# A change to a kernel

A Trainium2 kernel in Tile. Each change is traced through the code before it is run; then its result is given, and at the end why.

## The inputs

From the reference program:

~~~python
D_MODEL = 1024
BATCH = 1
SEQ = 256
DEPTH = 2
HEAD_DIM = 64
ROPE_THETA = 10000.0
RET_HEADS = 4
RET_DK = 64
RET_DV = 64
RET_CHUNK = 128
SWA_Q_HEADS = 6
SWA_KV_HEADS = 2
SWA_WINDOW = 128
SWA_BLOCK = 128
MLA_HEADS = 6
MLA_Q_RANK = 384
MLA_KV_RANK = 256
MLA_NOPE = 64
MLA_ROPE = 32
MLA_V = 64
MLA_BLOCK = 128
RET_W = RET_HEADS * RET_DV
SWA_W = SWA_Q_HEADS * HEAD_DIM
MLA_W = MLA_HEADS * MLA_V
D_MIX = RET_W + SWA_W + MLA_W
IN_SIZES = (
    RET_HEADS * RET_DK,
    RET_HEADS * RET_DK,
    RET_W,
    RET_W,
    SWA_Q_HEADS * HEAD_DIM,
    SWA_KV_HEADS * HEAD_DIM,
    SWA_KV_HEADS * HEAD_DIM,
    MLA_Q_RANK,
    MLA_KV_RANK,
    MLA_ROPE,
)
IN_COLS = sum(IN_SIZES)
N_EXPERTS = 16
N_GROUPS = 4
EXPERTS_PER_GROUP = N_EXPERTS // N_GROUPS
TOP_K = 2
D_EXPERT = 256
DEEPNORM_ALPHA = (2 * DEPTH) ** 0.25
DEEPNORM_BETA = (8 * DEPTH) ** -0.25
LN_EPS = 1e-5
RMS_EPS = 1e-6
NEG_INF = -1e30
DEPTH_2 = 1
N_ATTN_HEADS = 8
ATTN_WIDTH = N_ATTN_HEADS * HEAD_DIM
def setup_inputs(seed=0):
    out = dict(first_inputs(seed))
    for name, value in second_inputs(seed + 1).items():
        if name != "x":
            out[name + "_2"] = value
    return out
def setup_inputs(seed=0):
    import zlib
    import numpy as np
    out = dict(_drawn_inputs(seed))
    spreads = {}
    factors = {'ret_gn_w': 8.0,
     'swa_sinks': 8.0,
     'mla_q_norm_w': 5.343,
     'mla_kv_norm_w': 5.265,
     'norm1_g_2': 4.31,
     'conv_b_2': 6.33,
     'b_rg_2': 38.221,
     'b_ig_2': 32.626,
     'q_norm_g_2': 8.0,
     'k_norm_g_2': 8.0,
     'norm2_g_2': 9.439}
    for name, (base, spread) in spreads.items():
        noise = np.random.default_rng([zlib.crc32(name.encode()), seed]).standard_normal(out[name].shape)
        drawn = base * np.exp(spread * noise) if base else spread * noise
        out[name] = __import__('jax').numpy.asarray(drawn.astype(out[name].dtype))
    for name, factor in factors.items():
        out[name] = (out[name] * factor).astype(out[name].dtype)
    return out
~~~

## The kernel

This version passes the check below. Parts that the changes do not touch are left out, as marked.

~~~python
import math
from contextlib import ExitStack, nullcontext
import numpy as np
import concourse.bass as bass
import concourse.tile as tile
from concourse import mybir
from concourse._compat import with_exitstack
F32 = mybir.dt.float32
F32R = mybir.dt.float32r
BF = mybir.dt.bfloat16
I32 = mybir.dt.int32
AF = mybir.ActivationFunctionType
OP = mybir.AluOpType
AX = mybir.AxisListType
PSUM = bass.MemoryType.PSUM
P = 128
S = 256
D = 1024
KD = 8
DEPTH = 2
ALPHA = (2 * DEPTH) ** 0.25
LN_EPS = 1e-5
RMS_EPS = 1e-6
NEG = -1e30
CAP = 32
NE = 16
LIMIT = CAP
NU, NV, NH = 25, 17, 10
POOL_LO = {("wo", 2): (0, 2, 4, 6)}
HP = 100
DEEP = 2
ZB = "AB"
LOADS = 0
GELU = 1
MOE_U, MOE_V = 25, 7
ORD = 0
BY_TILE = True
ORDER2 = (4, 5, 6, 7, 0, 1, 2, 3)
AHEAD_MIX, AHEAD_MOE, AHEAD_IF, AHEAD_MLP = 12, 24, 10, 7
CST = {}
def _constants():
    cols = []
    def put(name, a):
        a = np.asarray(a, np.float64).reshape(P, -1)
        CST[name] = (sum(c.shape[1] for c in cols), a.shape[1])
        cols.append(a)
    r = np.arange(P)
    put("ident", np.eye(P))
    pos = np.arange(S, dtype=np.float64)
    def ang(d):
        inv = 10000.0 ** (-np.arange(0, d, 2, dtype=np.float64) / d)
        return pos[:, None] * inv[None, :]
    a32 = ang(32)
    c32 = np.concatenate([np.cos(a32), np.cos(a32)], 1)
    s32 = np.concatenate([-np.sin(a32), np.sin(a32)], 1)
    ii, jj = r[:, None], r[None, :]
    put("cos32", c32.reshape(2, P, 32).transpose(1, 0, 2))
    put("sin32", s32.reshape(2, P, 32).transpose(1, 0, 2))
    put("cosT", np.tile(c32.T, (4, 1)))
    put("sinT", np.tile(s32.T, (4, 1)))
    a64 = ang(64).reshape(2, P, 32).transpose(1, 0, 2)
    put("cos64", np.cos(a64))
    put("sin64", np.sin(a64))
    lg = np.log(1.0 - 2.0 ** (-5.0 - np.arange(4, dtype=np.float64)))
    rel = np.arange(S)[None, :] - r[:, None]
    dec = np.stack([np.where(rel >= 0, np.exp(np.maximum(rel, 0) * g), 0.0) * 0.125 for g in lg], 1)
    put("decay", dec)
    put("ntri", np.where(ii >= jj, -1.0, 0.0))
    put("slot", np.tile(np.where(np.arange(CAP) < LIMIT, np.arange(CAP) - 10000.0, 1.0), (P, 1)))
    return np.concatenate(cols, 1).astype(np.float32)
MASKS = ("m_causal", "m_prev", "m_stick", "before")
def _masks():
    r = np.arange(P)
    ii, jj = r[:, None], r[None, :]
    return np.concatenate([np.where(jj > ii, NEG, 0.0), np.where(jj <= ii, NEG, 0.0), np.where(ii >= jj, NEG, 0.0),
                           np.where(ii < jj, 1.0, 0.0)], 1).astype(np.float32)
_constants()
N_CST = sum(n for _, n in CST.values())
@with_exitstack
def tile_hybrid(ctx: ExitStack, tc: tile.TileContext, A, out, taps=None):
    nc = tc.nc
    PE, ACT, DVE, POOL = nc.tensor, nc.scalar, nc.vector, nc.gpsimd
    def pool(name, bufs, **kw):
        return ctx.enter_context(tc.tile_pool(name=name, bufs=bufs, **kw))
    cpool = pool("cpool", 1)
    sp = pool("sp", 1)
    psA = pool("psA", 4, space=PSUM)
    psB = pool("psB", 4, space=PSUM)
    count = [0]
    SIZES = {"u": (1024, NU), "v": (1024, NV), "h": (512, NH)}
    def st(shape, dt, tag, bufs=1):
        count[0] += 1
        name = f"{tag}_{count[0]}"
        if tag not in SIZES:
            return sp.tile(shape, dt, tag=tag, name=name, bufs=bufs)
        n, bufs = SIZES[tag]
        t = sp.tile([P, n], dt, tag=tag, name=name, bufs=bufs)
        dims = shape[1:]
        v = t[:, :math.prod(dims)]
        if len(dims) > 1:
            names = "abcd"[:len(dims)]
            v = v.rearrange(f"p ({' '.join(names)}) -> p {' '.join(names)}", **dict(zip(names, dims)))
        return v
    def bank(which):
        count[0] += 1
        p = psA if which == "A" else psB
        return p.tile([P, 512], F32, tag="ps" + which, name=f"ps{which}_{count[0]}")
    def dma(out_, in_):
        ins = nc.sync.dma_start(out=out_, in_=in_)
        if ORD:
            tc.keep_in_program_order(ins)
        return ins
    def late(ins):
        tc.keep_in_program_order(ins)
    def tap(name, aps):
        if taps and name in taps:
            for n, a in enumerate(aps):
                dma(taps[name][:, n, :], a)
    plan, spare, between, rows2 = [], set(), {}, {}
    def rows(ap, k0, n):
        return ap[k0 * P:(k0 + n) * P, :].rearrange("(j p) c -> p j c", p=P)
    def planned(name, ap, ks):
        k0 = 0
        for u, n in enumerate(ks):
            plan.append(((name, u), rows(ap, k0, n), n, ap.shape[-1]))
            k0 += n
    def plan_quad(l, q, part):
        es = range(4 * q, 4 * q + 4)
        for u in range(4 if part == "g" else 2):
            for e in es:
                if part == "g":
                    ap = rows(A["exp_w_gate_up"][l, e], 2 * u, 2)
                else:
                    ap = rows(A["exp_w_down"][l, e], 0, 2)[:, :, u * 512:u * 512 + 512]
                plan.append(((part, l, e, u), ap, 2, 512))
# ... lines 136 to 165 left out
    def pump(n=None):
        if n is not None:
            ahead[0] = n
        while len(loaded) < min(len(plan), taken[0] + ahead[0]):
            if len(loaded) in between:
                l = between.pop(len(loaded))
                rows2[l] = [bcast_row(A[n][l], D, "v") for n in ("ln2_g", "ln2_b")]
                if l == DEPTH - 1:
                    rows2[l].append(bcast_row(A["norm1_g_2"][0], D, "v"))
                else:
                    load_prm(l + 1)
            _, ap, a, b = plan[len(loaded)]
            t = st([P, a, b], F32, "v" if len(loaded) in spare else "u")
            dma(t, ap)
            loaded.append(t)
    def take(name):
        assert plan[taken[0]][0] == name, (plan[taken[0]][0], name)
        t = loaded[taken[0]] if taken[0] < len(loaded) else None
        taken[0] += 1
        pump()
        if t is None:
            t = loaded[taken[0] - 1]
        loaded[taken[0] - 1] = None
        return t
    ready = {}
    def unit_hi(name):
        raw = take(name)
        _, a, b = raw.shape
        hi, lo = st([P, a, b], F32R, "u"), st([P, a, b], F32R, "u")
        ready[name] = raw, hi, lo
        return ACT.copy(hi, raw)
    def unit_lo(name, eng):
        raw, hi, lo = ready[name]
        eng.tensor_tensor(lo, raw, hi.bitcast(F32), op=OP.subtract)
    def unit(name):
        if name not in ready:
            unit_hi(name)
            unit_lo(name, POOL if name[0] in POOL_LO and name[1] in POOL_LO[name[0]] else DVE)
        _, hi, lo = ready.pop(name)
        return [(hi[:, j, :], lo[:, j, :]) for j in range(hi.shape[1])]
    def units(name, n, prep=None):
        for u in range(n):
            if prep:
                prep(u)
            for w in unit((name, u)):
                yield w
    cst = cpool.tile([P, N_CST], F32, tag="cst", name="cst")
    def cv(name):
        o, n = CST[name]
        return cst[:, o:o + n]
    def load_cst(first, last):
        a, b = CST[first][0], sum(CST[last])
        return dma(cst[:, a:b], A["cst"][:, a:b])
    load_cst("ident", "sin32")
    xT0 = [st([P, 2, S], F32, "h") for _ in range(4)]
    for n in range(4):
# ... lines 222 to 224 left out
    def load_prm(l):
        prms.append(st([P, 384 + 256 + 256 + 12], F32, "v"))
        dma(prms[0][:, :902], A["prm"][l].partition_broadcast(P))
# ... lines 228 to 232 left out
    pump(12)
    ident = cv("ident")
    identB = cpool.tile([P, P], BF, tag="identB", name="identB")
    POOL.tensor_copy(identB, ident)
    masks = {}
    for n, m in enumerate(MASKS):
        masks[m] = cpool.tile([P, P], BF, tag=m, name=m)
        POOL.tensor_copy(masks[m], msk[:, n])
    onesB = cpool.tile([P, P], BF, tag="onesB", name="onesB")
    POOL.memset(onesB, 1.0)
    nones = cpool.tile([P, P], F32, tag="nones", name="nones")
    POOL.memset(nones, -1.0)
    mhalf = cpool.tile([P, 8], F32, tag="mhalf", name="mhalf")
    POOL.memset(mhalf, -0.5)
    krt = cpool.tile([P, 2, P], F32, tag="krt", name="krt")
    POOL.memset(krt, 0.0)
    gpad = cpool.tile([P, 2, 16], F32, tag="gpad", name="gpad")
    vpad = cpool.tile([P, 2, 24], F32, tag="vpad", name="vpad")
# ... lines 251 to 253 left out
    def bcast_row(src, n, tag):
        t = st([P, n], F32, tag)
        dma(t, src.partition_broadcast(P))
        return t
    rw = cpool.tile([P, KD, NE], F32, tag="rw", name="rw")
    rbias = cpool.tile([P, NE], F32, tag="rbias", name="rbias")
    rwg = cpool.tile([P, KD, 2 * DEPTH, NE], F32, tag="rwg", name="rwg")
    lnT = cpool.tile([P, 2, DEPTH, KD], F32, tag="lnT", name="lnT")
    rwb = cpool.tile([P, DEPTH, NE], F32, tag="rwb", name="rwb")
    def late_constants():
        late(load_cst("cos64", "slot"))
        late(dma(rw, A["router_w"].rearrange("(j p) c -> p j c", p=P)))
        late(dma(rbias, A["router_bias"].partition_broadcast(P)))
        late(dma(lnT, A["ln1_t"]))
        POOL.tensor_scalar(rbias, rbias, 0.5, None, op0=OP.add)
        for l in range(DEPTH):
            for n in range(2):
                POOL.tensor_tensor(rwg[:, :, 2 * n + l], rw, lnT[:, n, l, :, None].to_broadcast([P, KD, NE]), op=OP.mult)
    def router_constants():
        ps = bank("B")
        for k in range(KD):
            PE.matmul(ps[:, :4 * NE], nones, rwg[:, k].rearrange("p n e -> p (n e)"), start=k == 0, stop=k == KD - 1)
        pv = ps[:, :4 * NE].rearrange("p (n e) -> p n e", n=4)
        ACT.activation(rwb, pv[:, 2:4], AF.Copy, scale=-1.0)
        DVE.scalar_tensor_tensor(rwg[:, :, 0:2], pv[:, None, 0:2].to_broadcast([P, KD, 2, NE]), 1.0 / D, rwg[:, :, 0:2],
                                 op0=OP.mult, op1=OP.add)
    def rpow(dst, src):
        n = src.shape[-1]
        POOL.tensor_tensor(dst, src, mhalf[:, :n], op=OP.pow)
    def split_out(dst_hi, dst_lo, src):
        ACT.copy(dst_hi, src)
        DVE.tensor_tensor(dst_lo, src, dst_hi.bitcast(F32), op=OP.subtract)
    def transposed(src, i, emit):
        for hf in range(2):
            ps = bank("B")
            for b in range(4):
                k = hf * 4 + b
                PE.transpose(ps[:, b * P:(b + 1) * P], src[:, k * P:(k + 1) * P], ident)
            emit(hf, i, ps.rearrange("p (b t) -> p b t", b=4))
    def new_T():
        t = [(st([P, 4, S], F32R, "v"), st([P, 4, S], F32R, "v")) for _ in range(2)]
        return t, [(t[k // 4][0][:, k % 4, :], t[k // 4][1][:, k % 4, :]) for k in range(KD)]
    def make_xT(src, i, t):
        def emit(hf, i, ps):
            d = (slice(None), slice(None), slice(i * P, (i + 1) * P))
            split_out(t[hf][0][d], t[hf][1][d], ps)
        transposed(src, i, emit)
    def mm3(ps, a, b, first, last, **kw):
        (ah, al), (bh, bl) = a, b
        PE.matmul(ps, ah, bh, start=first, stop=False, **kw)
        PE.matmul(ps, ah, bl, start=False, stop=False, **kw)
        PE.matmul(ps, al, bh, start=False, stop=last, **kw)
    def tk(x, i):
        return x[0][:, i * P:(i + 1) * P], x[1][:, i * P:(i + 1) * P]
    def cl(w, a, b):
        return w[0][:, a:b], w[1][:, a:b]
    def tok_proj(xT, name, nu, n, prep=None, by_tile=False):
        res = [bank("A") for _ in range(2)]
        ws = units(name, nu, prep)
        if by_tile:
            ws = list(ws)
            for i in range(2):
                for k, w in enumerate(ws):
                    mm3(res[i][:, :n], tk(xT[k], i), w, k == 0, k == KD - 1)
        else:
            for k, w in enumerate(ws):
                for i in range(2):
                    mm3(res[i][:, :n], tk(xT[k], i), w, k == 0, k == KD - 1)
        return res
    def chan_proj(xT, name, nu, nf, emit):
        res = [bank("A") for _ in range(nf // 2)]
        kw = dict(skip_group_check=True)
        for k, w in enumerate(units(name, nu)):
            for f in range(nf):
                mm3(res[f // 2][:, (f % 2) * S:(f % 2 + 1) * S], cl(w, f * P, f * P + P), xT[k],
                    k == 0 and f % 2 == 0, k == KD - 1 and f % 2 == 1, **kw)
        for f2, ps in enumerate(res):
            emit(f2, ps.rearrange("p (f t) -> p f t", f=2))
    def out_proj(mixT, name, order, held, region=None, hook=None):
        acc = [[bank("A") for _ in range(2)] for _ in range(2)]
        ws = []
        def go(i, n, w, hfs=(0, 1)):
            for hf in hfs:
                mm3(acc[i][hf], tk(mixT[order[n]], i), cl(w, hf * 512, hf * 512 + 512), n == 0, n == KD - 1)
        for n, w in enumerate(units(name, KD)):
            if n < KD - held:
                go(0, n, w)
                go(1, n, w)
            else:
                ws.append((n, w))
        if hook:
# ... lines 345 to 353 left out
    HALF = [slice(0, 512), slice(512, 1024)]
    def residual(dst, resid, scale, acc, hf):
        c = HALF[hf]
        if scale == 1.0:
            DVE.tensor_tensor(dst[:, c], acc[hf], resid[:, c], op=OP.add)
        else:
            DVE.scalar_tensor_tensor(dst[:, c], resid[:, c], scale, acc[hf], op0=OP.mult, op1=OP.add)
    def ln_scale(bs):
        mv = st([P, 2], F32, "bn_m", 2)
        rs = st([P, 2], F32, "bn_r", 2)
        DVE.bn_aggr(mv, bs)
        POOL.tensor_scalar(rs[:, 0:1], mv[:, 1:2], LN_EPS, None, op0=OP.add)
        rpow(rs[:, 1:2], rs[:, 0:1])
        return mv[:, 0:1], rs[:, 1:2]
    def ln_stats(r):
        bs = st([P, 2, 6], F32, "bn_s", 2)
        for hf in range(2):
            DVE.bn_stats(bs[:, hf, :], r[:, HALF[hf]])
        return ln_scale(bs)
    def rms_scale(r):
        jk = st([P, 1024], F32, "v")
        ss = st([P, 3], F32, "rms_s", 2)
        ACT.activation(jk, r, AF.Square, accum_out=ss[:, 0:1])
        POOL.tensor_scalar(ss[:, 1:2], ss[:, 0:1], 1.0 / D, RMS_EPS, op0=OP.mult, op1=OP.add)
        rpow(ss[:, 2:3], ss[:, 1:2])
        return ss[:, 2:3]
    def rms_apply(r, scale, g):
        o = st([P, D], F32, "v")
        for c in HALF:
            DVE.scalar_tensor_tensor(o[:, c], r[:, c], scale, g[:, c], op0=OP.mult, op1=OP.mult)
        return o
    BLK = (slice(0, 128), slice(128, 384))
    def softmax_p(s, scale, sink):
# ... lines 387 to 390 left out
        for i in range(2):
            DVE.reduce_max(mx[:, i:i + 1], s[:, BLK[i]], axis=AX.X)
        if sink is None:
            DVE.tensor_scalar(nm, mx, -scale, None, op0=OP.mult)
        else:
            DVE.tensor_scalar(nm, mx, -scale, sink[1], op0=OP.mult, op1=OP.min)
        for i in range(2):
            ACT.activation(p[:, BLK[i]], s[:, BLK[i]], AF.Exp, bias=nm[:, i:i + 1], scale=scale,
                           accum_out=sm[:, i:i + 1])
        if sink is not None:
            es = st([P, 2], F32, "sm_e", 4)
            ACT.activation(es, nm, AF.Exp, bias=sink[0])
# ... lines 403 to 407 left out
    def transposed_p(p):
        ps = bank("B")
        pT = st([P, 384], F32, "h")
        for b in range(3):
            PE.transpose(ps[:, b * P:(b + 1) * P], p[:, b * P:(b + 1) * P], ident)
        ACT.copy(pT, ps[:, :384])
        return pT
    def weighted_v(pTs, vs, dst):
        ps = bank("B")
        for blk in range(2):
            for n in range(2):
                r = slice(64 * n, 64 * n + 64)
                if blk == 0:
                    PE.matmul(ps[r, 0:S], vs[n](0), pTs[n][:, 0:S], start=True, stop=False)
                else:
                    PE.matmul(ps[r, P:S], vs[n](1), pTs[n][:, S:384], start=False, stop=True)
        split_out(dst[0], dst[1], ps[:, :S])
    def run_heads(heads):
        ps, pTs = [], []
        for n in range(len(heads) + 1):
            if n < len(heads):
                ps.append(heads[n][0]())
            if n:
                pTs.append(transposed_p(ps[n - 1]))
                if n % 2 == 0:
                    weighted_v(pTs[-2:], [heads[n - 2][1], heads[n - 1][1]], heads[n - 1][2])
    def mix_layer(l, xT, prep=None):
# ... lines 435 to 441 left out
        mv = svm[:, 256:].rearrange("p (i c) -> p i c", i=2)
        with (tc.manual_schedule(engines={ACT.engine, DVE.engine}) if prep else nullcontext()):
            c0 = tok_proj(xT, ("c0", l), 4, 512, prep, BY_TILE and l > 0)
        cn = [st([P, 640], F32, "v") for _ in range(2)]
        ss = [st([P, 6], F32, "ml_s", 2) for _ in range(2)]
        for i in range(2):
# ... lines 448 to 450 left out
            rpow(ss[i][:, 4:5], ss[i][:, 2:3])
            ACT.copy(sv[:, i, :], c0[i][:, 384:512])
            DVE.scalar_tensor_tensor(cn[i][:, :384], c0[i][:, :384], ss[i][:, 4:5], cqg, op0=OP.mult, op1=OP.mult)
        c1 = tok_proj(xT, ("c1", l), 3, 320)
# ... lines 455 to 470 left out
        for dst, d0, k0, n in ((cq, 0, 0, 2), (cq, 2, 2, 1), (ck, 0, 3, 2)):
            ps = bank("B")
            for k in range(n):
                for i in range(2):
                    PE.transpose(ps[:, k * S + i * P:k * S + (i + 1) * P], cn[i][:, (k0 + k) * P:(k0 + k + 1) * P], ident)
            split_out(dst[0][:, d0:d0 + n, :], dst[1][:, d0:d0 + n, :], ps[:, :n * S].rearrange("p (k t) -> p k t", k=n))
        cqT = [(cq[0][:, k, :], cq[1][:, k, :]) for k in range(3)]
# ... lines 478 to 482 left out
        def sq_emit(f2, ps):
            if f2 == 0:
                ACT.copy(sqT[:, 0:2, :], ps)
            else:
                DVE.tensor_copy(skz[0:64, 0, :], ps[0:64, 1, :])
                DVE.tensor_copy(skz[64:128, 1, :], ps[64:128, 1, :])
                ACT.copy(sqT[:, 2, :], ps[:, 0, :])
        chan_proj(xT, ("c4", l), 4, 4, sq_emit)
        mqk = [[st([P, 3, S], F32, "v") for _ in range(2)] for _ in range(2)]
# ... lines 492 to 495 left out
        def nope(dst, cT, ws):
            ps = [bank("A") for _ in range(2)]
            for k, w in enumerate(ws):
                for f in range(3):
                    mm3(ps[f // 2][:, (f % 2) * S:(f % 2 + 1) * S], cl(w, f * P, f * P + P), cT[k],
                        k == 0 and f % 2 == 0, k == len(cT) - 1 and f > 0, **kw)
            for f0, n, p in ((0, 2, ps[0]), (2, 1, ps[1])):
                pv = p[:, :n * S].rearrange("p (f t) -> p f t", f=n)
                ACT.copy(dst[0][0:64, f0:f0 + n, :], pv[0:64])
                DVE.tensor_copy(dst[1][64:128, f0:f0 + n, :], pv[64:128])
        nope(mqk[0], cqT, units(("uqn", l), 2))
# ... lines 507 to 512 left out
        for b in range(2):
            t = st([P, 2, S], F32, "h")
            tb = cv("cosT" if b == 0 else "sinT")
            DVE.tensor_tensor(t[:96], ps2[b][:96].rearrange("p (f t) -> p f t", f=2),
                              tb[:96, None, :].to_broadcast([96, 2, S]), op=OP.mult)
            rp.append(t)
        for h in range(6):
            r = 32 * (h % 3)
            d = 64 if h % 2 == 0 else 32
            DVE.tensor_tensor(mqk[0][h % 2][d:d + 32, h // 2, :], rp[0][r:r + 32, h // 3, :], rp[1][r:r + 32, h // 3, :],
                              op=OP.add)
        wk = list(units(("ukv", l), 2))
        nope(mqk[1], ckT, [cl(w, 0, 384) for w in wk])
        ps = bank("B")
        for i in range(2):
            PE.transpose(ps[:, i * P:(i + 1) * P], krt[:, i, :], ident)
        ACT.copy(mqk[1][0][64:96], ps[64:96, None, :S].to_broadcast([32, 3, S]))
        DVE.tensor_copy(mqk[1][1][32:64], ps[32:64, None, :S].to_broadcast([32, 3, S]))
        for i in range(2):
            ps = bank("A")
            for k in range(2):
                mm3(ps[:, :384], tk(ckT[k], i), cl(wk[k], 384, 768), k == 0, k == 1)
            ACT.copy(mv[:, i, :], ps[:, :384])
        heads = []
        for f in range(3):
            for g in range(2):
                h = 3 * g + f
                def scores(f=f, g=g, h=h):
                    s = bank("B")
                    PE.matmul(s[:, 0:P], sqT[:, f, 0:P], skz[:, g, 0:P], start=True, stop=False)
                    PE.matmul(s[:, 0:P], identB, masks["m_causal"], start=False, stop=True)
                    PE.matmul(s[:, P:384], sqT[:, f, P:S], skz[:, g, :], start=True, stop=False)
                    PE.matmul(s[:, P:S], identB, masks["m_prev"], start=False, stop=False)
                    PE.matmul(s[:, S:384], identB, masks["m_causal"], start=False, stop=True)
                    return softmax_p(s, 0.125, (snk[:, h:h + 1], nsnk[:, h:h + 1]))
                heads.append((scores, lambda j, g=g: sv[:, j, g * 64:(g + 1) * 64], mix[f]))
        for h in range(6):
            def scores(h=h):
                q, k = mqk[0][h % 2][:, h // 2, :], mqk[1][h % 2][:, h // 2, :]
                s = bank("B")
                PE.matmul(s[:, 0:P], q[:, 0:P], k[:, 0:P], start=True, stop=False)
                PE.matmul(s[:, 0:P], identB, masks["m_causal"], start=False, stop=True)
                PE.matmul(s[:, P:384], q[:, P:S], k, start=True, stop=False)
                PE.matmul(s[:, S:384], identB, masks["m_causal"], start=False, stop=True)
                return softmax_p(s, 96.0 ** -0.5, None)
# ... lines 558 to 568 left out
        for i in range(2):
# ... lines 570 to 582 left out
            for b in range(4):
                PE.transpose(ps[:, b * P:(b + 1) * P], rf[:, b * P:(b + 1) * P], ident)
            pb = ps.rearrange("p (b t) -> p b t", b=4)
            ts_ = slice(i * P, (i + 1) * P)
            ACT.copy(rqT[:, :, ts_], pb[:, 0:2, :])
            DVE.tensor_copy(kz[0:64, 0:4:2, ts_], pb[0:64, 2:4, :])
            ACT.copy(kz[64:128, 1:4:2, ts_], pb[64:128, 2:4, :])
        c3 = tok_proj(xT, ("c3", l), 4, 512)
        rvg = st([P, 2, 2, 256], F32, "v")
        rv, rg = rvg[:, 0], rvg[:, 1]
        for i in range(2):
            th = st([P, 256], F32, "h")
            ACT.copy(rv[:, i, :], c3[i][:, 0:256])
            ACT.activation(th, c3[i][:, 256:512], AF.Tanh, scale=0.5)
            DVE.scalar_tensor_tensor(th, th, 1.0, c3[i][:, 256:512], op0=OP.add, op1=OP.mult)
# ... lines 598 to 622 left out
        DVE.reduce_sum(mu, ro8, axis=AX.X)
# ... lines 624 to 626 left out
        DVE.reduce_sum(va, o2, axis=AX.X)
# ... lines 628 to 631 left out
        DVE.tensor_tensor(ov, ov, rg, op=OP.mult)
        for f in range(2):
            ps = bank("B")
            for i in range(2):
                PE.transpose(ps[:, i * P:(i + 1) * P], ov[:, i, f * P:(f + 1) * P], ident)
            split_out(mix[6 + f][0], mix[6 + f][1], ps[:, :S])
        tap(f"ret{l}", [m[0].bitcast(F32) for m in mix[6:8]])
        return mix
    def router(l, mix, X, gb):
        zT = [st([P, 4, S], F32, "v") for _ in range(2)]
        Z = [st([P, D], F32, "v") for _ in range(2)]
# ... lines 643 to 646 left out
        def tl(tag, n=NE, dt=F32):
            return [st([P, n], dt, "ro_" + tag, 2) for _ in T2]
        lt, th, bi, sc, m8, rep, m8b = tl("lt"), tl("th"), tl("bi"), tl("sc"), tl("m8", 8), tl("rep", 8), tl("m8b", 8)
        eq, vr, sel, selB, ga, pos, gsum = (tl("eq", 4), tl("vr"), tl("sel"), tl("selB", dt=BF), tl("gat"), tl("pos"),
                                            tl("gsum", 2))
        two = [st([P, 4, 6], F32, "ro_two", 2) for _ in T2]
        ban = {}
        def added(i, hf, acc):
            residual(Z[i], X[i], ALPHA, acc[i], hf)
            DVE.bn_stats(bs[i][:, hf, :], Z[i][:, HALF[hf]])
        def turned(i, hf):
            ps = bank("B")
            for b in range(4):
                k = hf * 4 + b
                PE.transpose(ps[:, b * P:(b + 1) * P], Z[i][:, k * P:(k + 1) * P], ident)
            ACT.copy(zT[hf][:, :, i * P:(i + 1) * P], ps.rearrange("p (b t) -> p b t", b=4))
        def logits(i):
            if i == 0:
                ban["lg"] = bank("B")
            lgi = ban["lg"][:, i * NE:(i + 1) * NE]
            for k in range(KD):
                PE.matmul(lgi, zT[k // 4][:, k % 4, i * P:(i + 1) * P], rwg[:, k, l, :], start=k == 0, stop=k == KD - 1)
        def normed(i):
            mean, rstd = stats[i]
            zh, zl = [st([P, D], F32R, "v") for _ in T2]
            zhl.append((zh, zl))
            for c in HALF:
                DVE.tensor_scalar(Z[i][:, c], Z[i][:, c], mean, rstd, op0=OP.subtract, op1=OP.mult)
                ACT.copy(zh[:, c], Z[i][:, c])
            for c in HALF:
                POOL.tensor_tensor(zl[:, c], Z[i][:, c], zh[:, c].bitcast(F32), op=OP.subtract)
        def chosen(i):
# ... lines 679 to 681 left out
            DVE.scalar_tensor_tensor(bi[i], th[i], 0.5, rbias, op0=OP.mult, op1=OP.add)
            b4, t = bi[i].rearrange("p (g a) -> p g a", g=4), two[i]
            DVE.tensor_tensor(t[:, :, 0:2], b4[:, :, 0:2], b4[:, :, 2:4], op=OP.add)
            DVE.tensor_tensor(t[:, :, 2:5], b4[:, :, 0:3], b4[:, :, 1:4], op=OP.add)
# ... lines 686 to 698 left out
        def ranked(i):
            if i == 0:
                ban["rk"] = bank("A")
            rk = ban["rk"][:, 32 * i:32 * i + 32]
            PE.matmul(rk[:, 0:16], masks["before"], selB[i], start=True, stop=True)
            PE.matmul(rk[:, 16:32], onesB, selB[i], start=True, stop=True)
            DVE.scalar_tensor_tensor(pos[i], sel[i], -10000.0, rk[:, 0:16], op0=OP.mult, op1=OP.add)
            sl = st([P, NE, CAP], F32R, "h")
            big = [P, NE, CAP]
            DVE.tensor_tensor(sl, pos[i][:, :, None].to_broadcast(big), cv("slot")[:, None, :].to_broadcast(big),
                              op=OP.is_equal)
            sel1.append(sl)
        def gates(i):
            DVE.tensor_scalar(sc[i], th[i], 0.5, 0.5, op0=OP.mult, op1=OP.add)
            DVE.tensor_tensor(ga[i], sel[i], sc[i], op=OP.mult)
            DVE.reduce_sum(gsum[i][:, 0:1], ga[i], axis=AX.X)
            DVE.reciprocal(gsum[i][:, 1:2], gsum[i][:, 0:1])
            DVE.tensor_scalar(ga[i], ga[i], gsum[i][:, 1:2], None, op0=OP.mult)
            DVE.reduce_max(cnt[:, i:i + 1], ban["rk"][:, 32 * i + 16:32 * i + 32], axis=AX.X)
        XG, X1 = [], []
        SW = NE // 2 * CAP
        def new_inputs():
            XG[:] = [st([P, 2, 2, SW], F32, "v") for _ in range(KD // 2)]
        def gather(half, i, k, ps):
            c = slice(k * P, (k + 1) * P)
            oh = sel1[i][:, 8 * half:8 * half + 8, :]
            for n in T2:
                PE.matmul(ps, zhl[i][n][:, c], oh, start=n == 0, stop=n == 1)
        def scaled(dst, k, ps, eng):
            g, b = lnT[:, 0, l, k:k + 1], lnT[:, 1, l, k:k + 1]
            if eng is DVE:
                DVE.tensor_scalar(dst, ps, g, b, op0=OP.mult, op1=OP.add)
            else:
                ACT.activation(dst, ps, AF.Identity, scale=g, bias=b)
        def second_half():
            new_inputs()
            for k in range(KD):
                ps = bank("AB"[k % 2])
                for i in T2:
                    gather(1, i, k, ps[:, i * SW:(i + 1) * SW])
                scaled(XG[k // 2][:, k % 2], k, ps.rearrange("p (t s) -> p t s", t=2), (ACT, DVE)[k % 2])
            for i in T2:
                X1.append(st([P, D], F32, "v"))
                POOL.tensor_tensor(X1[i], zhl[i][0].bitcast(F32), zhl[i][1].bitcast(F32), op=OP.add)
                for n, op in enumerate((OP.mult, OP.add)):
                    POOL.tensor_tensor(X1[i], X1[i], gb[n], op=op)
        def hook(i, hf, acc):
            added(i, hf, acc)
            if (i, hf) == (0, 1):
                stats.append(ln_scale(bs[0]))
            elif (i, hf) == (1, 0):
                turned(0, 0)
                turned(0, 1)
                normed(0)
        region = tc.manual_schedule(engines={PE.engine, ACT.engine, DVE.engine, POOL.engine})
        out_proj(mix, ("wo", l), range(8), 4, region, hook)
        with tc.manual_schedule(engines={PE.engine, ACT.engine, DVE.engine, POOL.engine}):
            turned(1, 0)
            logits(0)
            turned(1, 1)
            stats.append(ln_scale(bs[1]))
            chosen(0)
            logits(1)
            normed(1)
            ranked(0)
            new_inputs()
            pump(MOE_U + MOE_V)
            chosen(1)
            for i in T2:
                later = []
                for n in range(KD // 2):
                    ps = bank("AB"[n % 2])
                    for j in range(2):
                        gather(0, i, 2 * n + j, ps[:, j * SW:(j + 1) * SW])
                    for j in range(2):
                        later.append((XG[n][:, j, i, :], 2 * n + j, ps[:, j * SW:(j + 1) * SW]))
                    if i == 0:
                        if n < 3:
                            for a in later:
                                scaled(*a, ACT)
                            later = []
                        if n == 2:
                            ranked(1)
                            gates(0)
                            gates(1)
                    else:
                        for a, eng in zip(later, (DVE, ACT)):
                            scaled(*a, eng)
                        later = []
                for a in later:
                    scaled(*a, DVE)
            sg = [st([P, NE, CAP], F32, "h") for _ in T2]
            for i in T2:
                POOL.tensor_tensor(sg[i], sel1[i].bitcast(F32), ga[i][:, :, None].to_broadcast([P, NE, CAP]), op=OP.mult)
            cint = st([P, 1], I32, "ro_ci")
            DVE.tensor_tensor(cnt[:, 2:3], cnt[:, 0:1], cnt[:, 1:2], op=OP.max)
            DVE.tensor_copy(cint, cnt[:, 2:3])
        most = nc.values_load(cint[0:1, 0:1], min_val=0, max_val=S)
        return X1, XG, second_half, sg, (ga, pos, most)
    def way_back(sg):
        gsl = st([P, 2, 4], F32, "ro_gsl")
        back = st([P, 2, 4, P], F32R, "v")
        for i in range(2):
            ps = bank("B")
            for q in range(4):
                PE.transpose(ps[:, q * P:(q + 1) * P], sg[i][:, 4 * q:4 * q + 4].rearrange("p e s -> p (e s)"), ident)
            pv = ps.rearrange("p (q t) -> p q t", q=4)
            DVE.reduce_sum(gsl[:, i], pv, axis=AX.X)
            DVE.tensor_scalar(back[:, i], pv, 0.0, None, op0=OP.not_equal)
        DVE.tensor_scalar(gsl, gsl, 0.5, None, op0=OP.mult)
        return gsl, back
    def swiglu(hp, gate, a):
        th = st([P, 256], F32, "h")
        ACT.activation(th, hp[:, 0:256], AF.Tanh, scale=0.5)
        DVE.scalar_tensor_tensor(th, th, 1.0, hp[:, 0:256], op0=OP.add, op1=OP.mult)
        DVE.scalar_tensor_tensor(a, hp[:, 256:512], gate, th, op0=OP.mult, op1=OP.mult)
    def transposed_a(a):
        ps = bank("B")
        aT = st([P, 2, P], F32, "h")
        for k in range(2):
            PE.transpose(ps[:, k * P:(k + 1) * P], a[:, k * P:(k + 1) * P], ident)
        ACT.copy(aT, ps[:, :256].rearrange("p (k s) -> p k s", k=2))
        return aT
    def experts(l, X1, XG, second_half, sg, route, params, gb2):
        T2 = range(2)
        def up(q):
            hp = [bank("B") for _ in T2]
            for u in range(4):
                w = [take(("g", l, 4 * q + e, u)) for e in range(4)]
                for j in range(2):
                    k = 2 * u + j
                    for i in T2:
                        for e in range(4):
                            c = (4 * (q % 2) + e) * CAP
                            PE.matmul(hp[i][32 * e:32 * e + 32, :], XG[u][:, j, i, c:c + CAP], w[e][:, j, :],
                                      start=k == 0, stop=k == KD - 1)
            return hp
        def gated(q, hp):
            a = [st([P, 256], F32, "h") for _ in T2]
            for i in T2:
                swiglu(hp[i], gsl[:, i, q:q + 1], a[i])
            return a
        def product(w, aT):
            yp = bank("B")
            for k in range(2):
                for e in range(4):
                    PE.matmul(yp[32 * e:32 * e + 32, :], aT[:, k, 32 * e:32 * e + 32], w[e][:, k, :], start=k == 0, stop=k == 1)
            y = [st([P, 512], F32R, "h") for _ in T2]
            split_out(y[0], y[1], yp)
            return y
        def returned(q, i, hf, y):
            for n in T2:
                PE.matmul(acc[i][hf], back[:, i, q, :], y[n], start=q == 0 and n == 0, stop=q == 3 and n == 1)
        def down(q, a):
            aT = [transposed_a(a[i]) for i in T2]
            for hf in T2:
                w = [take(("d", l, 4 * q + e, hf)) for e in range(4)]
                ys = [product(w, aT[i]) for i in T2]
                for i in T2:
                    returned(q, i, hf, ys[i])
        def last(w, a, added):
            aT = [transposed_a(a[i]) for i in T2]
            order = [(i, hf) for hf in T2 for i in T2]
            ys = []
            for n in range(6):
                if n < 4:
                    ys.append(product(w[order[n][1]], aT[order[n][0]]))
                if n > 1:
                    i, hf = order[n - 2]
                    returned(3, i, hf, ys[n - 2])
                    added(i, hf)
        hp = up(0)
        gsl, back = way_back(sg)
        a = gated(0, hp)
        for q in range(4):
            if q == 1:
                pump(16 + AHEAD_IF)
            b = gated(q + 1, up(q + 1)) if q < 3 else None
            if q == 0:
                second_half()
                acc = [[bank("A") for _ in range(2)] for _ in range(2)]
            if q == 2:
                moe_dense(l, X1, *route)
                params()
                pump(AHEAD_IF)
            if q < 3:
                down(q, a)
                a = b
        w = [[take(("d", l, 12 + e, hf)) for e in range(4)] for hf in T2]
        norm = second_norm(l, X1, acc, gb2)
        with tc.manual_schedule(engines={ACT.engine, DVE.engine, POOL.engine}):
            last(w, a, next(norm))
            return next(norm)
    def moe_dense(l, X, gat, pos, most):
        with tc.If(most > LIMIT):
            xF = [st([P, 4, S], F32, "v") for _ in range(2)]
            def emit(hf, i, ps):
                ACT.copy(xF[hf][:, :, i * P:(i + 1) * P], ps)
            for i in range(2):
                transposed(X[i], i, emit)
                DVE.scalar_tensor_tensor(gat[i], pos[i], LIMIT - 10000.0, gat[i], op0=OP.is_ge, op1=OP.mult)
            with tc.For_i(0, NE, 1) as e:
                eg = A["exp_w_gate_up"][l, bass.ds(e, 1)].rearrange("o (j p) c -> p (o j) c", p=P)
                ed = A["exp_w_down"][l, bass.ds(e, 1)].rearrange("o (j p) c -> p (o j) c", p=P)
                wg = [st([P, 2, 512], F32, "v") for u in range(4)]
                wd = [st([P, 1, D], F32, "v") for u in range(2)]
                for u in range(4):
                    dma(wg[u], eg[:, 2 * u:2 * u + 2, :])
                for u in range(2):
                    dma(wd[u], ed[:, u:u + 1, :])
                for i in range(2):
                    t = slice(i * P, (i + 1) * P)
                    hp = bank("B")
                    for k in range(KD):
                        PE.matmul(hp, xF[k // 4][:, k % 4, t], wg[k // 2][:, k % 2, :], start=k == 0, stop=k == KD - 1)
                    a = st([P, 256], F32, "h")
                    gh = st([P, 1], F32, "e_g", 2)
                    DVE.tensor_scalar(gh, gat[i][:, 0:1], 0.5, None, op0=OP.mult)
                    swiglu(hp, gh, a)
                    aT = transposed_a(a)
                    for c in HALF:
                        yp = bank("B")
                        for k in range(2):
                            PE.matmul(yp, aT[:, k, :], wd[k][:, 0, c], start=k == 0, stop=k == 1)
                        DVE.scalar_tensor_tensor(X[i][:, c], yp, 1.0 / ALPHA, X[i][:, c], op0=OP.mult, op1=OP.add)
                    nx = st([P, NE], F32, "ro_nx", 2)
                    DVE.tensor_copy(nx[:, 0:NE - 1], gat[i][:, 1:NE])
                    DVE.tensor_copy(nx[:, NE - 1:NE], gat[i][:, 0:1])
                    DVE.tensor_copy(gat[i], nx)
    def second_norm(l, X1, acc, gb):
        nxt = ("c0", l + 1) if l < DEPTH - 1 else ("vv", 2)
        final = l == DEPTH - 1
        tt, xT = new_T()
        r = [st([P, D], F32, "v") for _ in range(2)]
        o = [st([P, D], F32, "v") for _ in range(2)]
        bs = [st([P, 2, 6], F32, "bn_s", 2) for _ in range(2)]
        stats = []
        g, b = gb[3:5] if final else gb[0:2]
        def added(i, hf):
            residual(r[i], X1[i], ALPHA, acc[i], hf)
            if (i, hf) != (1, 1):
                DVE.bn_stats(bs[i][:, hf, :], r[i][:, HALF[hf]])
            if (i, hf) == (0, 1):
                stats.append(ln_scale(bs[0]))
                unit_hi((nxt, 0))
                unit_lo((nxt, 0), POOL)
        def normed(i, hf):
            c = HALF[hf]
            DVE.scalar_tensor_tensor(o[i][:, c], r[i][:, c], stats[i][0], g[:, c], op0=OP.subtract, op1=OP.mult)
            DVE.scalar_tensor_tensor(o[i][:, c], o[i][:, c], stats[i][1], b[:, c], op0=OP.mult, op1=OP.add)
            ps = bank("B")
            for n in range(4):
                k = hf * 4 + n
                PE.transpose(ps[:, n * P:(n + 1) * P], o[i][:, k * P:(k + 1) * P], ident)
            return ps.rearrange("p (b t) -> p b t", b=4)
        def halved(i, hf, ps):
            d = (slice(None), slice(None), slice(i * P, (i + 1) * P))
            split_out(tt[hf][0][d], tt[hf][1][d], ps)
        sc = [st([P, 4], F32, "rms_s", 2) for _ in range(2)]
        def standard(i):
            mean, rstd = stats[i]
            POOL.tensor_scalar(sc[i][:, 3:4], mean, -1.0, rstd, op0=OP.mult, op1=OP.mult)
            ACT.activation(r[i], r[i], AF.Identity, scale=rstd, bias=sc[i][:, 3:4])
        def whole(i):
            for n, op in enumerate((OP.mult, OP.add)):
                POOL.tensor_tensor(r[i], r[i], gb[n], op=op)
        def scale(i):
            t = sc[i]
            ACT.activation(o[i], r[i], AF.Square, accum_out=t[:, 0:1])
            POOL.tensor_scalar(t[:, 1:2], t[:, 0:1], 1.0 / D, RMS_EPS, op0=OP.mult, op1=OP.add)
            rpow(t[:, 2:3], t[:, 1:2])
            POOL.tensor_scalar(t[:, 3:4], t[:, 2:3], t[:, 2:3], 1.0 / 64, op0=OP.mult, op1=OP.mult)
        yield added
        ps = [normed(0, hf) for hf in range(2)]
        unit_hi((nxt, 1))
        DVE.bn_stats(bs[1][:, 1, :], r[1][:, HALF[1]])
        stats.append(ln_scale(bs[1]))
        halved(0, 0, ps[0])
        unit_lo((nxt, 1), DVE)
        halved(0, 1, ps[1])
        unit_hi((nxt, 2))
        unit_lo((nxt, 2), POOL)
        ps = [normed(1, 0)]
        unit_hi((nxt, 3))
        if final:
            standard(0)
            whole(0)
        halved(1, 0, ps[0])
        ps.append(normed(1, 1))
        unit_lo((nxt, 3), DVE)
        halved(1, 1, ps[1])
        if final:
            standard(1)
            scale(0)
            whole(1)
            scale(1)
            yield r, xT, sc
        else:
            yield o, xT, None
    def second_params():
        qg = st([P, 2], F32, "qkg")
        spl = st([P, 6, 4], F32, "spl")
        for n, nm in enumerate(("q_norm_g_2", "k_norm_g_2")):
            for b in range(2):
                late(dma(qg[64 * b:64 * b + 64, n:n + 1], A[nm].rearrange("o d -> d o")))
# ... lines 1004 to 1027 left out
    def first_x(n):
        d = (slice(None), slice(2 * (n % 2), 2 * (n % 2) + 2), slice(None))
        split_out(tt[n // 2][0][d], tt[n // 2][1][d], xT0[n])
    for l in range(DEPTH):
        pump(AHEAD_MIX)
        mix = mix_layer(l, xT, first_x if l == 0 else None)
        if l == 0:
            X = [st([P, D], F32, "v") for _ in range(2)]
# ... lines 1036 to 1038 left out
        gb = [bcast_row(A[n][l], D, "v") for n in ("ln1_g", "ln1_b")]
        X, XG, second_half, sg, route = router(l, mix, X, gb)
        if l == DEPTH - 1:
            params = second_params()
        gb2 = []
        def more():
            gb2[:] = rows2.pop(l)
            if l == DEPTH - 1:
                for n in range(2):
                    gb2.append(st([P, D], F32, "v"))
                    POOL.tensor_tensor(gb2[-1], gb2[n], gb2[2], op=OP.mult)
        X, xT, scale = experts(l, X, XG, second_half, sg, route, more, gb2)
        tap(f"x2_{l}", X)
    def mix_second(hT, params, scale):
# ... lines 1053 to 1058 left out
        def scale_row():
            ps = bank("B")
            for i in range(2):
                dg = st([P, P], F32, "h")
                POOL.tensor_scalar(dg, ident, scale[i][:, 2:3], -1.0, op0=OP.mult, op1=OP.mult)
                PE.matmul(ps[:, i * P:(i + 1) * P], nones, dg, start=True, stop=True)
            ACT.copy(srow, ps[:, :S])
        def scaled(dst):
            def emit(f2, ps):
                if dst is u0 and f2 == 0:
                    scale_row()
                DVE.tensor_tensor(dst[:, 2 * f2:2 * f2 + 2, :], ps, srow[:, None, :].to_broadcast([P, 2, S]), op=OP.mult)
            return emit
        u0 = st([P, 4, S], F32, "v")
        chan_proj(hT, ("xl", 2), 4, 4, scaled(u0))
# ... lines 1074 to 1087 left out
        def gate(n):
            for c2_ in range(2):
                ps = bank("B")
                for f in range(2):
                    c = 2 * c2_ + f
                    PE.matmul(ps[:, f * S:(f + 1) * S], gw[:, 4 * n + c, :], u[:, c, :], start=True, stop=True)
                for f in range(2):
                    c = 2 * c2_ + f
                    ACT.activation(gt[n][:, c, :], ps[:, f * S:(f + 1) * S], AF.Tanh, bias=hb[:, c, n:n + 1], scale=0.5)
# ... lines 1097 to 1116 left out
        def turned_heads(name, ns):
            for i in range(2):
                ps = bank("B")
                for b in range(4):
                    PE.transpose(ps[:, b * P:(b + 1) * P], ns[i][:, b * P:(b + 1) * P], ident)
                pb = ps.rearrange("p (b t) -> p b t", b=4)
                t = slice(i * P, (i + 1) * P)
                if name == "q":
                    ACT.activation(qT[:, :, t], pb, AF.Copy, scale=qg[:, 0:1])
                else:
                    for b in range(2):
                        r = slice(64 * b, 64 * b + 64)
# ... lines 1129 to 1139 left out
        DVE.scalar_tensor_tensor(a2, a2, 1.0, gt[0], op0=OP.add, op1=OP.mult)
        DVE.scalar_tensor_tensor(gt[1], gt[1], 1.0, u, op0=OP.add, op1=OP.mult)
        lru_act = ACT.activation(a2, a2, AF.Sqrt)
        DVE.scalar_tensor_tensor(gt[1], gt[1], 0.5, a2, op0=OP.mult, op1=OP.mult)
# ... lines 1144 to 1151 left out
        tc.add_manual_dep(both.ins, lru_act.ins.name, mybir.DependencyInfo(mybir.DependencyClass.NoSync,
                          mybir.DependencyReason.DATA), reason="its table is another")
        def gelu():
            ge = st([P, 4, S], F32, "v")
# ... lines 1156 to 1168 left out
        def first():
            return tc.high_priority(HP) if HP else nullcontext()
        def head(h):
            f, kk = h // 2, kz[h % 2][:, h // 2, :]
# ... lines 1173 to 1184 left out
        def head_w(z, sps):
            PE.matmul(z[:, 0:S], cv("ntri"), sps[:, 0:S], start=False, stop=False, **kw)
            PE.matmul(z[:, P:S], nones, sps[:, S:384], start=False, stop=False, **kw)
            PE.matmul(z[:, S:384], cv("ntri"), sps[:, S:384], start=False, stop=True, **kw)
            wT = st([P, 384], F32, "h")
            ACT.activation(wT, z[:, :384], AF.Exp)
            return wT
# ... lines 1192 to 1214 left out
        for hf in range(2):
# ... lines 1216 to 1220 left out
    def mlp_up(g, ws):
        ps = bank("B")
        for k, w in enumerate(ws):
            for f in range(2):
                mm3(ps[:, f * S:(f + 1) * S], cl(w, f * P, f * P + P), hT[k], k == 0 and f == 0, k == KD - 1 and f == 1,
                    skip_group_check=True)
        return ps
    def mlp_act(ps):
        rl = st([P, 2, S], F32, "h")
        uh = st([P, 2, S], F32R, "h")
        ul = st([P, 2, S], F32R, "h")
        ACT.activation(rl, ps.rearrange("p (f t) -> p f t", f=2), AF.Relu)
        DVE.tensor_tensor(rl, rl, rl, op=OP.mult)
        split_out(uh, ul, rl)
        return uh, ul
    def mlp_down(g, uT, ws):
        for i in range(2):
            for f in range(2):
                for hf in range(2):
                    mm3(acc[i][hf], tk((uT[0][:, f, :], uT[1][:, f, :]), i), cl(ws[f], hf * 512, hf * 512 + 512),
                        g == 0 and f == 0, g == 15 and f == 1)
    uw = list(units(("up", 0), 2))
    ps = mlp_up(0, uw)
# ... lines 1244 to 1256 left out
        for hf in range(2):
            residual(y, X2[i], 1.0, acc[i], hf)
            dma(out[i * P:(i + 1) * P, HALF[hf]], y[:, HALF[hf]])
_INS = ['x', 'w_in', 'ret_gn_w', 'swa_sinks', 'mla_q_norm_w', 'mla_kv_norm_w', 'mla_w_uq', 'mla_w_ukv', 'w_out',
        'ln1_g', 'ln1_b', 'router_w', 'router_bias', 'exp_w_gate_up', 'exp_w_down', 'ln2_g', 'ln2_b', 'norm1_g_2',
        'w_in_2', 'w_rg_2', 'w_ig_2', 'q_norm_g_2', 'k_norm_g_2', 'w_out_2', 'norm2_g_2', 'w_up_2', 'w_down_2']
def _cols():
    o = np.cumsum([0, 256, 256, 256, 256, 384, 128, 128, 384, 256, 32])
    rq, rk, rv, rg, sq, sk, sv, cq, ckv, kr = [np.arange(o[i], o[i + 1]) for i in range(10)]
    sq = sq.reshape(2, 3, 64).transpose(1, 0, 2).reshape(-1)
    return np.concatenate([cq, sv, ckv, kr, np.roll(kr, 16), sq, sk, rq, rk, rv, rg])
def _arrays(inputs):
# ... lines 1269 to 1282 left out
    ln = np.stack([np.asarray(inputs["ln1_g"]), np.asarray(inputs["ln1_b"])])
    a["ln1_t"] = np.ascontiguousarray(ln.reshape(2, DEPTH, KD, P).transpose(3, 0, 1, 2))
    a["x_t"] = np.ascontiguousarray(a["x"].T.reshape(KD, P, S).transpose(1, 0, 2))
    a["prm"] = np.concatenate([a.pop(n) for n in ("mla_q_norm_w", "mla_kv_norm_w", "ret_gn_w", "swa_sinks")], 1)
    a["cst"] = _constants()
    a["msk"] = _masks()
    return a
def kernel(**inputs):
    import concourse.bacc as _bacc
    from concourse.bass_utils import run_bass_kernel_spmd as _run
    nc = _bacc.Bacc("TRN2", target_bir_lowering=False, num_devices=1)
    arrays = {f"in_{n}_dram": a for n, a in _arrays(inputs).items()}
    aps = {n[3:-5]: nc.dram_tensor(n, a.shape, mybir.dt.from_np(a.dtype), kind="ExternalInput").ap()
           for n, a in arrays.items()}
    out = nc.dram_tensor("out_0_dram", (S, D), F32, kind="ExternalOutput").ap()
    with tile.TileContext(nc) as tc:
        tile_hybrid(tc, aps, out)
    r = _run(nc, [arrays], core_ids=[0])
    return r.results[0]["out_0_dram"].reshape(1, S, D)
~~~

## The check

Each version is built for the chip and then run in the instruction-level simulator with its race detector on. The run must end, and the outputs must be finite and agree with the reference within bounds. A version can fail by a data race, a semaphore race, a deadlock, NaN or inf, wrong values, a read of memory that it has not written, or a refusal by the build. The simulator fills memory that was never written with NaN and refuses most reads of bytes that still belong to an earlier tile. Tile gives a tile its slot at its first write; tiles of one tag take their slots in the order in which the code first writes them, while other ready work may be reordered; a deadlock over slots is found when the kernel is built. The race detector takes semaphore waits and drains, with what follows from them, as order. Queue order serves between TensorE's matmuls and transposes, except in the row-tile case below; on another engine it does not order a compute instruction's write after an earlier compute instruction's read, whatever the distance. It also counts as data races, when nothing orders them, two engines on one PSUM bank and 32-partition quadrant, reads included; two matmuls from different row tiles of one tiling mode into one bank and quadrant; and two Pool instructions in which different Q7 cores both read or both write the same 16 partitions, the cores being counted from each operand's start partition. A wait on an engine's compute instruction covers its earlier compute instructions. Most reads of SBUF or PSUM bytes last written under another tensor's name are refused, padding included.

## Change 1, to the kernel above

~~~diff
--- before.py
+++ after.py
@@ -35,6 +35,7 @@
 MOE_U, MOE_V = 25, 7
 ORD = 0
 BY_TILE = True
+FALL = 3, 2
 ORDER2 = (4, 5, 6, 7, 0, 1, 2, 3)
 AHEAD_MIX, AHEAD_MOE, AHEAD_IF, AHEAD_MLP = 12, 24, 10, 7
 CST = {}
@@ -812,8 +813,8 @@
         ACT.activation(th, hp[:, 0:256], AF.Tanh, scale=0.5)
         DVE.scalar_tensor_tensor(th, th, 1.0, hp[:, 0:256], op0=OP.add, op1=OP.mult)
         DVE.scalar_tensor_tensor(a, hp[:, 256:512], gate, th, op0=OP.mult, op1=OP.mult)
-    def transposed_a(a):
-        ps = bank("B")
+    def transposed_a(a, ps=None):
+        ps = bank("B") if ps is None else ps
         aT = st([P, 2, P], F32, "h")
         for k in range(2):
             PE.transpose(ps[:, k * P:(k + 1) * P], a[:, k * P:(k + 1) * P], ident)
@@ -824,6 +825,8 @@
         def up(q):
             hp = [bank("B") for _ in T2]
             for u in range(4):
+                if (q, u) == FALL:
+                    moe_dense(l, X1, *route)
                 w = [take(("g", l, 4 * q + e, u)) for e in range(4)]
                 for j in range(2):
                     k = 2 * u + j
@@ -878,7 +881,6 @@
                 second_half()
                 acc = [[bank("A") for _ in range(2)] for _ in range(2)]
             if q == 2:
-                moe_dense(l, X1, *route)
                 params()
                 pump(AHEAD_IF)
             if q < 3:
@@ -892,10 +894,13 @@
     def moe_dense(l, X, gat, pos, most):
         with tc.If(most > LIMIT):
             xF = [st([P, 4, S], F32, "v") for _ in range(2)]
-            def emit(hf, i, ps):
-                ACT.copy(xF[hf][:, :, i * P:(i + 1) * P], ps)
+            one, two = bank("B"), bank("B")
             for i in range(2):
-                transposed(X[i], i, emit)
+                for hf in range(2):
+                    for b in range(4):
+                        k = hf * 4 + b
+                        PE.transpose(one[:, b * P:(b + 1) * P], X[i][:, k * P:(k + 1) * P], ident)
+                    ACT.copy(xF[hf][:, :, i * P:(i + 1) * P], one.rearrange("p (b t) -> p b t", b=4))
                 DVE.scalar_tensor_tensor(gat[i], pos[i], LIMIT - 10000.0, gat[i], op0=OP.is_ge, op1=OP.mult)
             with tc.For_i(0, NE, 1) as e:
                 eg = A["exp_w_gate_up"][l, bass.ds(e, 1)].rearrange("o (j p) c -> p (o j) c", p=P)
@@ -908,19 +913,17 @@
                     dma(wd[u], ed[:, u:u + 1, :])
                 for i in range(2):
                     t = slice(i * P, (i + 1) * P)
-                    hp = bank("B")
                     for k in range(KD):
-                        PE.matmul(hp, xF[k // 4][:, k % 4, t], wg[k // 2][:, k % 2, :], start=k == 0, stop=k == KD - 1)
+                        PE.matmul(one, xF[k // 4][:, k % 4, t], wg[k // 2][:, k % 2, :], start=k == 0, stop=k == KD - 1)
                     a = st([P, 256], F32, "h")
                     gh = st([P, 1], F32, "e_g", 2)
                     DVE.tensor_scalar(gh, gat[i][:, 0:1], 0.5, None, op0=OP.mult)
-                    swiglu(hp, gh, a)
-                    aT = transposed_a(a)
+                    swiglu(one, gh, a)
+                    aT = transposed_a(a, two)
                     for c in HALF:
-                        yp = bank("B")
                         for k in range(2):
-                            PE.matmul(yp, aT[:, k, :], wd[k][:, 0, c], start=k == 0, stop=k == 1)
-                        DVE.scalar_tensor_tensor(X[i][:, c], yp, 1.0 / ALPHA, X[i][:, c], op0=OP.mult, op1=OP.add)
+                            PE.matmul(one, aT[:, k, :], wd[k][:, 0, c], start=k == 0, stop=k == 1)
+                        DVE.scalar_tensor_tensor(X[i][:, c], one, 1.0 / ALPHA, X[i][:, c], op0=OP.mult, op1=OP.add)
                     nx = st([P, NE], F32, "ro_nx", 2)
                     DVE.tensor_copy(nx[:, 0:NE - 1], gat[i][:, 1:NE])
                     DVE.tensor_copy(nx[:, NE - 1:NE], gat[i][:, 0:1])
~~~

### Trace

Step 1. The hunks, in order.
- `FALL = 3, 2`: a new module tuple.
- `transposed_a(a, ps=None)`: the PSUM bank may now come from the caller.
- `up(q)`: before the takes of `(q, u) == FALL`, it calls `moe_dense(l, X1, *route)`.
- The `q == 2` branch: the old `moe_dense` call goes; `params()` and `pump(AHEAD_IF)` stay.
- `moe_dense` prologue: `one, two = bank("B"), bank("B")`; eight groups' worth of transposes go into `one` in place of `transposed`.
- Loop body: the `hp` and `yp` banks become `one`; `transposed_a` gets `two`.

Step 2. Is the call reached exactly once per layer? `up` runs with q = 0, then `up(q + 1)` for 0, 1, 2, so q = 1, 2, 3. `(q, u) == FALL` compares two-tuples and holds only at q = 3, u = 2. `route` is `(ga, pos, most)`, already a parameter of `experts`, and `moe_dense` is bound before `experts` is called. The names resolve.

Step 3. PSUM slots in psB, which has 4. At the call, `hp = [bank("B") for _ in T2]` of `up(3)` has been written at u = 0 and 1 and is read only later by `gated(3, hp)`, so two slots are held. `one` and `two` need the other two. Who held those before? `down(1, a)` ran before `up(3)`: its `aT` banks are freed by `ACT.copy(aT, ...)` and its `yp` by `split_out`. `up(2)`'s banks were read by `gated(2, ...)` in trip q = 1. None waits on anything after the If. The count is 2 + 2 = 4, and the If now asks for no further bank: `transposed_a(a, two)` skips `bank("B")`. With the old body, rotating banks would have shared two slots; the new one fixes them.

Step 4. Does the open group in `hp` survive? At u = 0 and 1, k = 0..3 were accumulated with `start=k == 0`; k = 4..7 follow with start false. The If's matmuls use `start=k == 0` in `one`, a different bank. The Trainium skill's PSUM page states that a first matmul clears the bits of the 2 KiB bank holding its output and only that bank, so the bits of `hp` stay set. The sums continue correctly, whether or not the If is taken.

Step 5. Reuse of `one` in the prologue. For i = 0, hf = 0 four transposes fill 512 columns, then `ACT.copy` reads the bank; hf = 1 writes it again. Four such trips occur, ending at i = 1, hf = 1. Each rewrite is a write after a read by another engine on one tile, which Tile orders with a semaphore. The destination `xF[hf][:, :, i*P:(i+1)*P]` is the same slice as before, and all four are covered, so both `xF` tiles are whole before the loop reads them.

Step 6. Reuse in the loop, e = 0, i = 0. Eight matmuls write `one` over k = 0..7. `swiglu(one, gh, a)` reads it by ACT (Tanh), then by DVE through `th`, then by DVE again; the DVE read needs ACT's `th`, so the two engines do not overlap on the bank. `transposed_a` writes `two[:, :256]` and ACT reads it. For the first half, k = 0 and 1 write `one` after DVE's last `swiglu` read, since `aT` depends on `a`; DVE adds into `X`. The second half rewrites `one` only after that DVE read. At i = 1 the eight matmuls follow the last DVE read. At e = 1 through e = 15 the back edge is a full barrier, so the loop-carried reuse is ordered as well.

Step 7. `two` is named outside the loop but first written inside it. Could the slot be granted to somebody else between trips? No other psB tile is first written in the loop body, and every accessor of `two` is there too. Each trip writes columns 0..255 before reading them, so no unwritten column is read.

Step 8. Values. `X1` is computed in `second_half`, called at q = 0, well before. The move puts the add ahead of `up(3)`'s second half, which reads `XG`, not `X1`. `gat` is rotated and masked only inside the If; `sg`, `gsl` and `back` were formed earlier. `second_norm` still reads `X1` after the update. The order of the arithmetic is unchanged.

Step 9. Space in tag "v", 17 slots. The If adds 2 `xF` + 4 `wg` + 2 `wd` = 8. Live across it: `X1` 2, `back` 1, and `XG[2]`, `XG[3]`, because u = 2 and 3 now come after. `XG[0]` and `XG[1]` were last read at u = 0 and 1. That is 13. The rows of `pump`'s `between` add up to 3 (two `ln2` rows plus `norm1_g_2` or the next `prm`), giving 16. Weight units listed in `spare` also take "v". The old position gave 14 plus such units; the new one gives at most 16 plus them. The lines that fill `spare` and `between` are left out, so one slot of margin is visible and cannot be settled further.

Step 10. Tag "u", 25 slots. With ahead = 26, before the old If 80 expert units were taken and 106 loaded, 26 outstanding. At the new place 64 + 8 = 72 are taken and 98 loaded, again 26 outstanding. The outstanding number is unchanged, though which of them are `spare` is in the left-out lines. The taken units' matmuls precede the If in code, so their slots can be freed.

Step 11. Tag "h", 10 slots: `a` of q = 2 holds 2, and inside the If `a`, `th` and `aT` come and go. The gate tiles have their own tag. This has ample room.

Step 12. Weighing. Bank count, accumulation state, ordering and values close on printed lines. The riskiest new access is the second half of `up(3)` accumulating into `hp` after the If; the separate banks `one, two = bank("B"), bank("B")` close it. The remaining doubt is a slot shortage in "v", met at build as a deadlock, where `XG[2]` and `XG[3]` now stay live; the choice of u = 2 leaves the printed sum within 17. A pass is the forecast, with deadlock as the main alternative.

Verdict before the run: it passes the check (chance of passing: 70 in 100).

### Result

The version passed the check.

## Why change 1 passed

A near version deadlocked:

~~~text
DeadlockException: Deadlock detected!
Tile psB_536_2342 (needed by I-2339, BassTileConditionalBlock from kernel.py::895) is waiting for a slot of tag 'psB' of pool 'psB' (bufs=4); only 2 of that tag's slots are held (by psB_521_2283, psB_522_2284), but this control-flow block can't start until as many are free as its body uses.
[cut]
~~~

From that version to this one:

~~~diff
--- before.py
+++ after.py
@@ -814,6 +814,6 @@
         DVE.scalar_tensor_tensor(th, th, 1.0, hp[:, 0:256], op0=OP.add, op1=OP.mult)
         DVE.scalar_tensor_tensor(a, hp[:, 256:512], gate, th, op0=OP.mult, op1=OP.mult)
-    def transposed_a(a):
-        ps = bank("B")
+    def transposed_a(a, ps=None):
+        ps = bank("B") if ps is None else ps
         aT = st([P, 2, P], F32, "h")
         for k in range(2):
@@ -895,8 +895,11 @@
         with tc.If(most > LIMIT):
             xF = [st([P, 4, S], F32, "v") for _ in range(2)]
-            def emit(hf, i, ps):
-                ACT.copy(xF[hf][:, :, i * P:(i + 1) * P], ps)
+            one, two = bank("B"), bank("B")
             for i in range(2):
-                transposed(X[i], i, emit)
+                for hf in range(2):
+                    for b in range(4):
+                        k = hf * 4 + b
+                        PE.transpose(one[:, b * P:(b + 1) * P], X[i][:, k * P:(k + 1) * P], ident)
+                    ACT.copy(xF[hf][:, :, i * P:(i + 1) * P], one.rearrange("p (b t) -> p b t", b=4))
                 DVE.scalar_tensor_tensor(gat[i], pos[i], LIMIT - 10000.0, gat[i], op0=OP.is_ge, op1=OP.mult)
             with tc.For_i(0, NE, 1) as e:
@@ -911,17 +914,15 @@
                 for i in range(2):
                     t = slice(i * P, (i + 1) * P)
-                    hp = bank("B")
                     for k in range(KD):
-                        PE.matmul(hp, xF[k // 4][:, k % 4, t], wg[k // 2][:, k % 2, :], start=k == 0, stop=k == KD - 1)
+                        PE.matmul(one, xF[k // 4][:, k % 4, t], wg[k // 2][:, k % 2, :], start=k == 0, stop=k == KD - 1)
                     a = st([P, 256], F32, "h")
                     gh = st([P, 1], F32, "e_g", 2)
                     DVE.tensor_scalar(gh, gat[i][:, 0:1], 0.5, None, op0=OP.mult)
-                    swiglu(hp, gh, a)
-                    aT = transposed_a(a)
+                    swiglu(one, gh, a)
+                    aT = transposed_a(a, two)
                     for c in HALF:
-                        yp = bank("B")
                         for k in range(2):
-                            PE.matmul(yp, aT[:, k, :], wd[k][:, 0, c], start=k == 0, stop=k == 1)
-                        DVE.scalar_tensor_tensor(X[i][:, c], yp, 1.0 / ALPHA, X[i][:, c], op0=OP.mult, op1=OP.add)
+                            PE.matmul(one, aT[:, k, :], wd[k][:, 0, c], start=k == 0, stop=k == 1)
+                        DVE.scalar_tensor_tensor(X[i][:, c], one, 1.0 / ALPHA, X[i][:, c], op0=OP.mult, op1=OP.add)
                     nx = st([P, NE], F32, "ro_nx", 2)
                     DVE.tensor_copy(nx[:, 0:NE - 1], gat[i][:, 1:NE])
~~~

The place most likely to break is psB, with 4 slots. At `(q, u) == FALL`, the two `hp` banks of `up(3)` hold k = 0..3 and still await k = 4..7 and then the reads in `gated(3, hp)`; those reads write "h" tiles that the code first writes after the If's own "h" tiles, so the banks cannot be released before the If. `one, two = bank("B"), bank("B")` keeps the body to two psB tiles: every prologue transpose, every matmul and the `yp` products use `one`, and `transposed_a(a, two)` takes no bank of its own. 2 held + 2 needed = 4.

The near version asked for a new bank for each half in `transposed` and for each `hp`, `transposed_a` and `yp`: 4 in the prologue and 8 in the loop body as written. Its message says only 2 slots were held, by psB_521_2283 and psB_522_2284 (likely the `hp` pair), yet the block "can't start until as many are free as its body uses". The If waits for those banks, and they wait for the reads in `gated(3, hp)`, whose "h" tiles come after the If's. That rule comes from the message; the counts come from the code. In the kernel before the change the same body stood after `gated(q + 1, up(q + 1))`, which had read the `hp` banks, so they could be released.

Reuse of `one` across engines is ordered by Tile's tile dependencies.

On a chip. No chip run of this version is shown, and a pass in the simulator leaves that open.

The trace in hindsight. Step 3 decided it with 2 + 2 = 4 and "asks for no further bank".

Step 3 is false in "rotating banks would have shared two slots": the near version, with that body, deadlocked with only 2 slots held, because the block reserves its banks before it starts.

Step 1 is false in "eight groups' worth of transposes": 2 × 2 = 4 groups of four, 16 transposes, as step 5 counts.

Steps 9 and 10 rested on left-out `spare` and `between` lines; 13, 16, 72 and 98 recount correctly. The pass settles the "v" and "u" slot doubts for the build. Step 12 ranked the accumulation and "v" above psB, where the near version failed.

To carry over. When a Tile If is moved to a point where PSUM tiles stay live across it, count the tiles of the tag that its whole body uses, up to the tag's `bufs`, against the slots that are free at entry or already held by those tiles, since the block starts only when these cover that count and its rotating tiles do not make do with fewer.
